# A change to a kernel

A Trainium2 kernel in raw Bass. Each change is traced through the code before it is run; then its result is given, and at the end why.

## The inputs

From the reference program:

~~~python
D_MODEL = 1024
BATCH = 1
SEQ = 256
DEPTH = 4
N_MIXERS = 3
Q_BLOCK = 128
RMS_EPS = 1e-6
SB_HEADS = 16
SB_HEAD_DIM = D_MODEL // SB_HEADS
S5_GROUP = 16
S5_GROUPS = D_MODEL // S5_GROUP
S5_STATE = 64
S5_DT_MIN = 1e-3
S5_DT_MAX = 1e-1
MLA_HEADS = 16
MLA_NOPE = 64
MLA_ROPE = 32
MLA_V = 64
MLA_Q_RANK = 384
MLA_KV_RANK = 256
ROPE_THETA = 10000.0
D_FF = 2816
N_EXPERTS = 8
TOP_K = 2
D_FF_EXPERT = 1408
N_SB = (DEPTH + 2) // 3
N_S5 = (DEPTH + 1) // 3
N_MLA = DEPTH // 3
N_DENSE = (DEPTH + 1) // 2
N_MOE = DEPTH // 2
kernel_name = 'hybrid_stickbreak_s5_mla_moe_trunk'
~~~

The reference program's inputs, by name, type and shape:

~~~text
x: float32 [1, 256, 1024]
norm_mix: float32 [4, 1024]
norm_ffn: float32 [4, 1024]
final_norm: float32 [1024]
sb_w_qkv: float32 [2, 1024, 3072]
sb_w_o: float32 [2, 1024, 1024]
s5_lambda_re: float32 [1, 64, 64]
s5_lambda_im: float32 [1, 64, 64]
s5_log_dt: float32 [1, 64]
s5_b_re: float32 [1, 64, 64, 16]
s5_b_im: float32 [1, 64, 64, 16]
s5_c_re: float32 [1, 64, 16, 64]
s5_c_im: float32 [1, 64, 16, 64]
s5_d: float32 [1, 1024]
s5_w_glu: float32 [1, 1024, 2048]
mla_w_in: float32 [1, 1024, 672]
mla_q_norm: float32 [1, 384]
mla_w_q_b: float32 [1, 384, 1536]
mla_kv_norm: float32 [1, 256]
mla_w_kv_b: float32 [1, 256, 2048]
mla_w_o: float32 [1, 1024, 1024]
ffn_w_gate_up: float32 [2, 1024, 5632]
ffn_w_down: float32 [2, 2816, 1024]
moe_w_router: float32 [2, 1024, 8]
moe_b_router: float32 [2, 8]
moe_w_gate_up: float32 [2, 8, 1024, 2816]
moe_w_down: float32 [2, 8, 1408, 1024]
~~~

## The kernel

This version passes the check below. Parts that the changes do not touch are left out, as marked.

~~~python
from contextlib import ExitStack
import numpy as np
import concourse.bass as bass
from concourse import mybir
F32 = mybir.dt.float32
F32R = mybir.dt.float32r
U32 = mybir.dt.uint32
I32 = mybir.dt.int32
ALU = mybir.AluOpType
ACT = mybir.ActivationFunctionType
AX = mybir.AxisListType
P = 128
D = 1024
L = 256
TT = L // P
KC = D // P
# ... lines 17 to 50 left out
    half = ROPE // 2
# ... lines 52 to 83 left out
def weight_pieces():
    pieces = []
    base = {}
# ... lines 87 to 97 left out
    def mark(name):
        base[name] = len(pieces)
    DCOLS = widths(D)
    def add_sb(a):
        mark(f"sb{a}")
        for i in range(3):
            add_cols("sb_w_qkv", (a,), D, [(i * D + c, w) for c, w in DCOLS])
        add_cols("sb_w_o", (a,), D, DCOLS)
# ... lines 106 to 115 left out
    for c0, cw in DCOLS:
# ... lines 117 to 120 left out
    for half in range(2):
        add_cols("mla_w_q_b", (0,), QR, [(half * 768, 768)])
        add_cols("mla_w_kv_b", (0,), KVR, [(half * 1024, 1024)])
    add_cols("mla_w_o", (0,), D, DCOLS)
# ... lines 125 to 127 left out
    return pieces, base
# ... lines 129 to 138 left out
def hybrid_trunk(nc, consts, gain_cols, w_all, x_in, norm_mix, norm_ffn, final_norm, lam_re_in, lam_im_in,
                 log_dt_in, s5_bc, s5_skip, mla_q_norm, mla_kv_norm, w_router,
                 b_router, moe_w_gate_up, moe_w_down, out):
    pieces, base = weight_pieces()
    DCOLS = widths(D)
# ... lines 144 to 147 left out
    with ExitStack() as ctx:
# ... lines 149 to 151 left out
        def sem(name):
            sems[name] = ctx.enter_context(nc.semaphore(name))
            return sems[name]
        PS = ctx.enter_context(nc.psum_tensor("PS", [P, 8, 512], F32))
# ... lines 156 to 200 left out
                    ("pp", [P, 2, 2, L], F32), ("y1", [P, 2, 512], F32), ("dd", [P, 2, P], F32), ("yt", [P, 2, L], F32),
                    ("sgl", [P, TT, W], F32), ("prod", [P, TT, W], F32),
                    ("pad_s5", [P, 3 * KB], F32),
                    ("decay", [P, 2, 4, L // 4], F32), ("kb", [P, 2, 4, P], F32), ("xx", [P, 2, 2, 4, L // 4], F32))
        s5g = s5m
        mo = stage(H, ("hh", [P, TT, D], F32R), ("hl", [P, TT, D], F32R),
                   ("gt", [P, D], F32), ("msg", [P, W], F32), ("mact", [P, W], F32),
                   ("mhi0", [P, W], F32R), ("mhi1", [P, W], F32R),
                   ("mlo0", [P, W], F32R), ("mlo1", [P, W], F32R),
                   ("pick", [P, TT, P], F32R), ("put", [P, TT, P], F32R),
                   ("yhi", [P, D], F32R), ("ylo", [P, D], F32R),
                   ("wr", [P, KC, NE], F32), ("wrh", [P, KC, NE], F32R), ("wrl", [P, KC, NE], F32R),
                   ("lg", [P, TT, NE], F32), ("top", [P, TT, NE], F32), ("topi", [P, TT, NE], U32),
                   ("topf", [P, TT, NE], F32), ("oh", [P, TT, 2, NE], F32), ("sel", [P, TT, NE], F32),
                   ("gw", [P, TT, 4], F32), ("route", [P, NE, 3, TT], F32), ("rb", [P, NE], F32), ("cmx", [P, 1], F32), ("lgt", [NE, L], F32),
                   ("cur", [P, 2, TT], F32), ("curg", [P, TT], F32), ("ysb", [P, D], F32),
                   ("rk", [P, TT, 2], F32), ("off", [P, TT, 2], F32), ("offi", [P, TT, 2], I32),
                   ("use", [P, TT, 2], F32), ("gy", [P, TT, 2], F32))
        h = mo["h"]
        fetched = stage(("pad_yg", [P, TT, D], F32), ("yg", [P, 2 * TT, D], F32))
        ov = stage(("pad_ov", [P, 8 * KB], F32), ("oT", [P, KC, P], F32), ("owg", [P, KC, P], F32),
                   ("owu", [P, KC, P], F32), ("owd", [P, D], F32), ("osilu", [P, P], F32), ("oact", [P, P], F32),
                   ("oy", [P, D], F32), ("opick", [P, TT, P], F32), ("oput", [P, TT, P], F32))
        ml = stage(("cn", [P, TT, QR + KVR + ROPE], F32), ("pad_ml", [P, 11 * KB - TT * (QR + KVR + ROPE)], F32),
                   ("mg", [P, QR + KVR], F32), ("pad_ml2", [P, 5 * KB - QR - KVR], F32),
                   ("kTm", [QH, HEADS, L], F32), ("vm", [P, TT, D], F32),
                   ("qt", [P, TT, HEADS // 2 * QH], F32), ("rt", [P, 4 * TT * HEADS // 2 * 16], F32),
                   ("pad_ml3", [P, 3 * KB], F32), ("st", [P, 12], F32), ("nm", [P, 4, 2], F32), ("mx", [P, 4, 2], F32),
                   ("sm", [P, HEADS, 2], F32), ("ri", [P, 2, 4], F32))
        mlb = stage(("qTm", [QH, HEADS, L], F32), ("pad_mlb", [P, 24 * KB], F32),
                    ("pb0", [P, 384], F32), ("pb1", [P, 384], F32), ("pb2", [P, 384], F32), ("pb3", [P, 384], F32),
                    ("pt0", [P, 384], F32), ("pt1", [P, 384], F32), ("ot", [P, 2, TT, 256], F32))
        ml.update({k: v for k, v in mlb.items()})
        tabs = nc.dram_tensor("s5_tables", [KC, P, SLOT], F32, kind="Internal").ap()
        y_mem = nc.dram_tensor("expert_rows", [(NE - 1) * P, D], F32, kind="Internal").ap()
        afd = nc.dram_tensor("s5_rows_af", [ST, 8, P], F32, kind="Internal").ap()
        raw_in = [sem(f"raw_in{i}") for i in range(RAW)]
        hi_done = sem("hi_done")
        lo_done = sem("lo_done")
        w_used = sem("w_used")
# ... lines 241 to 247 stand in the diff
        nrm_sq, nrm_ms, nrm_rs, nrm_h = sem("nrm_sq"), sem("nrm_ms"), sem("nrm_rs"), sem("nrm_h")
        nrm_tp, nrm_hi, nrm_lo = sem("nrm_tp"), sem("nrm_hi"), sem("nrm_lo")
        out_s = sem("out_s")
        CHAIN_V = [0]
        def split3(pe, o, st, mv, start, stop):
            (sh, sl), (mh, mlw) = st, mv
            pe.matmul(o, sh, mlw, start=start, stop=False, skip_group_check=True)
            pe.matmul(o, sl, mh, start=False, stop=False, skip_group_check=True)
            return pe.matmul(o, sh, mh, start=False, stop=stop, skip_group_check=True)
        def wpiece(p, k, w):
            v = [q[p % SPL][:, 0:k * w].rearrange("p (k w) -> p k w", k=k) for q in (whi, wlo)]
            return v[0], v[1]
        def at(pair, *ix):
            return pair[0][ix], pair[1][ix]
        TAB0 = base["s5"] + RAW - 1
        assert KC % RAW == 0
        def table(c):
            return raw[(TAB0 + c) % RAW]
        def table_in(eng, c):
            eng.wait_ge(raw_in[(TAB0 + c) % RAW], 16 * ((TAB0 + c) // RAW + 1))
        def psize(p0):
            return pieces[p0][3] // P * pieces[p0][5]
        def load_piece(sp, p0, de=0):
            if TAB0 <= p0 < base["moe0"]:
                sp.wait_ge(s5_o, p0 + 1 - TAB0 + KC - RAW)
            elif p0 >= RAW:
                sp.wait_ge(lo_done, p0 - RAW + 1 + MOE_PIECES * de)
            n = psize(p0)
            src = w_all[p0] if type(de) is int else \
                w_all[bass.ds(p0 + MOE_PIECES * de, 1)].rearrange("a p n -> (a p) n")
            sp.dma_start(raw[p0 % RAW][:, 0:n], src[:, 0:n]).then_inc(raw_in[p0 % RAW], 16)
        def split_hi(act, p0, de=0):
            if p0 >= NP:
                return
            n = psize(p0)
            act.wait_ge(raw_in[p0 % RAW], 16 * (p0 // RAW + 1 + (KC // RAW if p0 >= TAB0 else 0))
                        + 16 * (MOE_PIECES // RAW) * de)
            if p0 >= SPL:
                act.wait_ge(w_used, p0 - SPL + 1 + MOE_PIECES * de)
            act.activation(whi[p0 % SPL][:, 0:n], raw[p0 % RAW][:, 0:n], ACT.Copy).then_inc(hi_done, 1)
# ... lines 288 to 314 left out
        def sp_program(sp):
# ... lines 316 to 319 left out
            for p0 in range(base["s5"] + RAW - 1):
# ... lines 321 to 323 left out
                if p0 == base["sb0"] + 8 + SPL + RAW:
                    s5_taps_load(sp, 0)
                    s5_powers_load(sp, 0)
                if p0 == base["sb0"] + 9 + SPL + RAW:
                    s5_taps_store(sp, 0)
                    s5_taps_load(sp, 1)
                    s5_powers_store(sp, 0)
                    s5_powers_load(sp, 1)
                for c in range(1, KC):
                    if p0 == base["dense0"] + (ND["d", c - 3] if c >= 3 else ND["g", c - 1]) + SPL + RAW:
                        s5_powers_store(sp, c)
                        if c + 1 < KC:
                            s5_powers_load(sp, c + 1)
                    if p0 == base["dense0"] + ND["u", c - 1] + SPL + RAW:
                        s5_taps_store(sp, c)
                        if c + 1 < KC:
                            s5_taps_load(sp, c + 1)
            s5_loads(sp)
            for p0 in range(base["s5"] + RAW - 1, base["moe0"]):
                load_piece(sp, p0)
            sp.wait_ge(s5_o, KC)
            moe_loads(sp, 0)
            for p0 in range(base["mla"], base["moe1"]):
                load_piece(sp, p0)
            moe_loads(sp, 1)
            for t in range(TT):
                sp.wait_ge(nrm_h, TT * WHOLE[8] + t + 1)
                sp.dma_start(out[0].rearrange("(t p) d -> t p d", p=P)[t], h[:, t, :]).then_inc(out_s, 16)
            sp.wait_ge(out_s, 16 * TT)
        def moe_loads(sp, m):
            b = base[f"moe{m}"]
            with sp.Fori(0, NE) as e:
                for s in range(MOE_PIECES):
                    load_piece(sp, b + s, e)
        def x_ready(eng, n, t):
            if n == 0:
                eng.wait_ge(x_in_s[t], 16)
            else:
                eng.wait_ge(x_up, TT * (n - 1) + t + 1)
        STAGES = ["sb0", "dense0", "s5", "moe0", "mla", "dense1", "sb1", "moe1"]
        def held_back(n, count):
            return range(base[STAGES[n]] + SPL - count, base[STAGES[n]] + SPL) if 1 <= n < 8 else ()
        WHOLE = {2: 0, 3: 1, 7: 2, 8: 3}
# ... lines 367 to 374 stand in the diff
                    6: ((0, 0), (1, 0), (2, 0), (3, 0), (0, 1), (1, 1), (2, 1), (3, 1))}
        def chunk(n, k):
            bank, half = CHUNK_AT[n][k]
            return PS[:, bank, half * L:half * L + L]
        def gain_of(n, k):
            return gain_t[:, n * KC + k:n * KC + k + 1]
# ... lines 381 to 387 stand in the diff
                                     x[:, t, k * P:(k + 1) * P], ident)
                i.then_inc(nrm_tp, 1)
        def rows_sq(act, n):
            for t in range(TT):
                x_ready(act, n, t)
                act.activation(h[:, t, :], x[:, t, :], ACT.Square, accum_out=stat[:, 0, t:t + 1])\
                    .then_inc(nrm_sq, 1)
        def norm_act(act, n):
            if n not in WHOLE:
                if n == 0:
# ... lines 398 to 407 stand in the diff
                if n == 6:
                    split_hi(act, base["sb1"] + 1)
                rows_sq(act, n)
                for p0 in held_back(n, 1):
                    split_hi(act, p0)
                return
            rows_sq(act, n)
            for p0 in held_back(n, 2 if n == 2 else 1):
                split_hi(act, p0)
            if n == 8:
                return
            if n in (3, 7):
                act.wait_ge(m_wr, 32 * (n // 4 + 1))
                act.activation(mo["wrh"][:], mo["wr"][:], ACT.Copy).then_inc(m_hi, 1)
            for j in range(4):
                act.wait_ge(nrm_tp, TP0[n] + j + 1)
                if n == 2:
                    act.activation(s5m["hTf"][:, 2 * j:2 * j + 2, :].rearrange("p k l -> p (k l)"), PS[:, j, :],
                                   ACT.Copy).then_inc(nrm_hi, 1)
                else:
                    act.activation(hT_hi[:, 2 * j:2 * j + 2, :].rearrange("p k l -> p (k l)"), PS[:, j, :],
                                   ACT.Copy).then_inc(nrm_hi, 1)
        def mean_sq(dve, n):
            for t in range(TT):
                dve.wait_ge(nrm_sq, TT * n + t + 1)
                dve.tensor_scalar(stat[:, 1, t:t + 1], stat[:, 0, t:t + 1], 1.0 / D, EPS, ALU.mult, ALU.add)\
                    .then_inc(nrm_ms, 1)
        def norm_dve(dve, n):
            if n not in WHOLE:
                for k in range(KC):
                    dve.wait_ge(nrm_hi, TP0[n] + k + 1)
                    dve.scalar_tensor_tensor(out=hT_lo[:, k, :], in0=chunk(n, k), scalar=gain_of(n, k),
                                             in1=hT_hi[:, k, :].bitcast(F32), op0=ALU.mult, op1=ALU.subtract)\
                        .then_inc(nrm_lo, 1)
                if n == 0:
                    split_first_lo(dve)
                mean_sq(dve, n)
                if n in (0, 6):
                    for t in range(TT):
                        dve.wait_ge(nrm_rs, TT * n + t + 1)
                        dve.tensor_scalar(RS_DIAG[:, t, :], ident, stat[:, 2, t:t + 1], None, ALU.mult)\
# ... lines 449 to 453 left out
            for t in range(TT):
                dve.wait_ge(nrm_rs, TT * n + t + 1)
                if t == 0:
                    dve.wait_ge(gain_in, 16 * (WHOLE[n] + 1))
# ... lines 458 to 463 left out
            for j in range(4 if n not in (2, 8) else 0):
                dve.wait_ge(nrm_hi, TP0[n] + j + 1)
                v = slice(2 * j, 2 * j + 2)
                dve.tensor_tensor(hT_lo[:, v, :].rearrange("p k l -> p (k l)"), PS[:, j, :],
                                  hT_hi[:, v, :].rearrange("p k l -> p (k l)").bitcast(F32), ALU.subtract)\
                    .then_inc(nrm_lo, 1)
# ... lines 470 to 472 left out
        def norm_pool(pool, n):
# ... lines 474 to 479 left out
            if n in (2, 7):
                pool.wait_ge(nrm_h, TT * (WHOLE[n] + 1))
                pool.dma_start(gain[:], gain_src(n + 1)).then_inc(gain_in, 16)
        def gain_after_sb(pool, a, n):
            pool.wait_ge(at_q, PAIRS * (a + 1))
            pool.wait_ge(at_k, PAIRS * (a + 1))
            pool.dma_start(gain[:], gain_src(n)).then_inc(gain_in, 16)
        def keep_warm(pe, bank, count):
            for _ in range(count):
                pe.matmul(PS[:, bank, :], ident, cst[:, C_IOTA:C_IOTA + 512], start=True, stop=True,
                          skip_group_check=True)
        WARM_BANK = (None, 7, 0, 4, 0, 7, 0, 7, None)
        def norm_pe(pe, n):
            if n == 0:
                pe.wait_ge(cst_in, 16)
                for t in range(TT):
                    pe.wait_ge(x_in_s[t], 16)
                    for k in range(KC):
                        bank = CHUNK_AT[0][k][0]
                        i = pe.transpose(PS[:, bank, t * P:(t + 1) * P], x[:, t, k * P:(k + 1) * P], ident)
                        if t == TT - 1:
                            i.then_inc(nrm_tp, 1)
                return
            if n == 4:
                keep_warm(pe, WARM_BANK[n], 4)
                for t in range(TT):
                    x_ready(pe, n, t)
                turn_x(pe, n, range(KC))
                return
            if n == 3:
                pe.wait_ge(s5_pr, 2)
            keep_warm(pe, WARM_BANK[n], 4)
            for t in range(TT):
                pe.wait_ge(nrm_h, TT * WHOLE[n] + t + 1)
                for k in range(KC):
                    o = (k % 2) * L + t * P
                    i = pe.transpose(PS[:, k // 2, o:o + P], h[:, t, k * P:(k + 1) * P], ident)
                    if t == TT - 1 and k % 2:
                        i.then_inc(nrm_tp, 1)
            keep_warm(pe, 7, 2)
        def hT_ready(pe, n, k=KC - 1):
            pe.wait_ge(nrm_lo, LO0[n] + (k // 2 if n in WHOLE else k) + 1)
# ... lines 522 to 528 stand in the diff
                piece_ready(pe, p)
                wp = wpiece(p, KC, w)
                for t in range(TT):
                    for k in range(KC):
                        if i == 0 and t == 0:
# ... lines 534 to 542 stand in the diff
                dve.wait_ge(w_used, b0 + i + 1)
                for t in range(TT):
# ... lines 545 to 552 stand in the diff
                        between()
        def proj_act(act, b0):
            for i in range(len(DCOLS) - 1):
                split_hi(act, b0 + i + SPL)
        at_q, at_k, at_va, at_vd = sem("at_q"), sem("at_k"), sem("at_va"), sem("at_vd")
        at_z, at_self, at_l, at_sp, at_m = (sem("at_z"), sem("at_self"), sem("at_l"),
                                                sem("at_sp"), sem("at_m"))
        at_c, at_w, at_wm, at_pv, at_oh, at_ol = (sem("at_c"), sem("at_w"), sem("at_wm"), sem("at_pv"),
                                                  sem("at_oh"), sem("at_ol"))
        NB = D // P
        QT, KT, VV = att["qT"], att["kT"], att["vv"]
        AZ, SP_, PW = [att["az0"], att["az1"]], [att["sp0"], att["sp1"]], [att["pw0"], att["pw1"]]
        QKB = ((4, 5, 6), (7, 2, 3))
        QKW = [w // P for _, w in DCOLS]
        def qk_bank(n, c):
            return PS[:, QKB[n % 2][c], 0:L]
        def zpair(i):
            return PS[:, 2 * (i % 3):2 * (i % 3) + 2, 0:384]
        RS_DIAG, RS_ROW = att["az0"][:, :, 0:P], gain[:, 0:L]
        def first_columns(pe, p, norm):
            wp = wpiece(p, KC, W)
            def part(c, ks):
                for k in ks:
                    last = split3(pe, qk_bank(0, c), at(wp, slice(None), k, slice(c * P, (c + 1) * P)),
                                  at((hT_hi, hT_lo), slice(None), k, slice(None)), k == 0, k == KC - 1)
                return last
            if norm == 0:
                hT_ready(pe, norm)
                pe.wait_ge(first_lo, 1)
                for c in range(QKW[0]):
                    part(c, range(4))
# ... lines 584 to 595 stand in the diff
                        hT_ready(pe, norm, k)
                    last = part(c, (k,))
            last.then_inc(w_used, 1)
            if norm == 0:
                pe.wait_ge(cst2_in, 16)
            for t in range(TT):
                pe.wait_ge(rs_diag, 2 * (norm // 6) + t + 1)
                last = pe.matmul(PS[:, 0, t * P:(t + 1) * P], ones, RS_DIAG[:, t, :], start=(t == 0), stop=(t == TT - 1),
                                 skip_group_check=True)
            last.then_inc(rs_bc, 1)
        def sb_pe(pe, a, n):
            b0 = base[f"sb{a}"]
            norm = n
            for s in range(2):
                for i, (c0, w) in enumerate(DCOLS):
                    p = b0 + 3 * s + i
                    wp = wpiece(p, KC, w)
                    n = 3 * s + i
                    if n == 0:
                        first_columns(pe, p, norm)
                        continue
                    piece_ready(pe, p)
                    if n in (2, 3, 4):
                        pe.wait_ge(at_q, NB * a + sum(QKW[:n - 1]))
                    elif n == 5:
                        pe.wait_ge(at_k, NB * a + QKW[0])
                    for c in range(w // P):
                        for k in range(KC):
                            last = split3(pe, qk_bank(n, c), at(wp, slice(None), k, slice(c * P, (c + 1) * P)),
                                          at((hT_hi, hT_lo), slice(None), k, slice(None)), k == 0, k == KC - 1)
                    last.then_inc(w_used, 1)
            for i, (c0, w) in enumerate(DCOLS):
                p = b0 + 6 + i
                piece_ready(pe, p)
                wp = wpiece(p, KC, w)
                if i == 1:
                    pe.wait_ge(at_k, NB * (a + 1))
                if i == 2:
                    pe.wait_ge(at_va, 3 * a + 1)
                    pe.wait_ge(at_vd, 3 * a + 1)
                for t in range(TT):
# ... lines 637 to 640 left out
                last.then_inc(w_used, 1)
# ... lines 642 to 693 left out
            proj_pe(pe, b0 + 9, lambda k: pe.wait_ge(at_ol, PAIRS * a + k + 1), norm + 1)
        def sb_act(act, a, n):
            b0 = base[f"sb{a}"]
            for i, (c0, w) in enumerate(DCOLS):
# ... lines 698 to 701 left out
            for i, (c0, w) in enumerate(DCOLS):
                act.wait_ge(w_used, b0 + 6 + i + 1)
# ... lines 704 to 729 left out
        def sb_dve(dve, a, n):
            b0 = base[f"sb{a}"]
            def link(ins):
                CHAIN_V[0] += 1
                ins.then_inc(chain_v, 1)
# ... lines 735 to 737 left out
            for i, (c0, w) in enumerate(DCOLS):
                dve.wait_ge(w_used, b0 + i + 1)
# ... lines 740 to 744 left out
            for i, (c0, w) in enumerate(DCOLS):
                dve.wait_ge(w_used, b0 + 3 + i + 1)
# ... lines 747 to 750 left out
            for i, (c0, w) in enumerate(DCOLS):
                dve.wait_ge(w_used, b0 + 6 + i + 1)
# ... lines 753 to 764 left out
                    dve.wait_ge(at_oh, PAIRS * a + k + 1)
                    dve.tensor_tensor(hT_lo[:, k, :], PS[:, 6 + k % 2, 0:L], hT_hi[:, k, :].bitcast(F32),
                                      ALU.subtract).then_inc(at_ol, 1)
                if a == 0 and i >= 2:
                    s5_turns_dve(dve, i - 2)
            if a == 0:
                s5_taps_dve(dve, 0)
                proj_dve(dve, b0 + 9, lambda: s5_powers_dve(dve, 0))
            else:
                proj_dve(dve, b0 + 9)
        def sb_pool(pool, a, n):
            def strict(t):
                for j in range(2):
                    v = t[:, j, :].rearrange("p (c q) -> p c q", q=P)[:, 0:3:2, :]
                    last = pool.affine_select(out=v, in_=v, compare_op=ALU.is_gt, fill=0.0, base=0,
                                              pattern=[[0, 2], [1, P]], channel_multiplier=-1)
                return last
            for i in range(PAIRS + 1):
                if i < PAIRS:
                    pool.wait_ge(at_sp, PAIRS * a + i + 1)
                    strict(SP_[i % 2]).then_inc(at_m, 1)
                if i >= 1:
                    pool.wait_ge(at_w, PAIRS * a + i)
                    strict(PW[(i - 1) % 2]).then_inc(at_wm, 1)
        f_silu, f_mul, f_tp, f_hi, f_lo = sem("f_silu"), sem("f_mul"), sem("f_tp"), sem("f_hi"), sem("f_lo")
        f_down = sem("f_down")
        JD = len(GU_D)
        AHI, ALO = [ff["ahi0"], ff["ahi1"]], [ff["alo0"], ff["alo1"]]
        def numbered(n):
            return {key: s for s, key in enumerate(ffn_order(n))}
        ND, NX = numbered(JD), numbered(len(GU_E))
        def turn_at(j):
            return (4 if j == 1 else 2) * 512
        def dense_pe(pe, f, n):
            b0 = base[f"dense{f}"]
            def gate_or_up(kind, j):
                p, w = b0 + ND[kind, j], GU_D[j][1]
                piece_ready(pe, p)
                wp = wpiece(p, KC, w)
                bank = 0 if kind == "g" else 2
                by_chunk = kind == "g" and j == 0
# ... lines 806 to 812 stand in the diff
                                  at((hT_hi, hT_lo), slice(None), k, slice(t * P, (t + 1) * P)),
                                  at(wp, slice(None), k, slice(None)), k == 0, k == KC - 1)
                last.then_inc(w_used, 1)
            def last_downs():
                for half in range(2):
                    for t in range(TT):
                        for i in (JD - 2, JD - 1):
                            p, kc = b0 + ND["d", i], GU_D[i][1] // P
                            if half == 0 and t == 0:
                                piece_ready(pe, p)
                                pe.wait_ge(f_lo, JD * f + i + 1)
                            wp = wpiece(p, kc, D)
                            for c in range(kc):
                                s = slice(c * L + t * P, c * L + (t + 1) * P)
                                last = split3(pe, PS[:, 4 + 2 * t + half, :], (AHI[i % 2][:, s], ALO[i % 2][:, s]),
                                              at(wp, slice(None), c, slice(half * 512, half * 512 + 512)),
                                              False, i == JD - 1 and c == kc - 1)
                            if half == 1 and t == TT - 1:
# ... lines 831 to 839 stand in the diff
                        pe.wait_ge(f_silu, JD * f + j)
                    gate_or_up("g", j)
                if 1 <= j <= JD:
                    pe.wait_ge(f_mul, JD * f + j)
                    for c in range(GU_D[j - 1][1] // P):
                        for t in range(TT):
                            o = turn_at(j) + c * L + t * P
                            last = pe.transpose(psf[:, o:o + P], ff["act"][:, t, c * P:(c + 1) * P], ident)
                    last.then_inc(f_tp, 1)
                if j == JD + 1:
                    last_downs()
                elif 2 <= j < JD:
                    i = j - 2
                    p, kc = b0 + ND["d", i], GU_D[i][1] // P
                    piece_ready(pe, p)
                    pe.wait_ge(f_lo, JD * f + i + 1)
                    wp = wpiece(p, kc, D)
                    for t in range(TT):
                        for half in range(2):
                            for c in range(kc):
                                s = slice(c * L + t * P, c * L + (t + 1) * P)
                                last = split3(pe, PS[:, 4 + 2 * t + half, :], (AHI[i % 2][:, s], ALO[i % 2][:, s]),
                                              at(wp, slice(None), c, slice(half * 512, half * 512 + 512)),
                                              i == 0 and c == 0, False)
                    last.then_inc(w_used, 1)
                if j < JD:
                    if j >= 2:
                        pe.wait_ge(f_lo, JD * f + j)
                    gate_or_up("u", j)
        def dense_act(act, f, n):
            b0 = base[f"dense{f}"]
            for j in range(JD + 2):
                if j < JD:
                    p, w = b0 + ND["g", j], GU_D[j][1]
                    act.wait_ge(w_used, p + 1)
                    if j >= 1:
                        act.wait_ge(f_mul, JD * f + j)
                    else:
                        act.wait_ge(nrm_rs, TT * (n + 1))
                    for t in range(TT):
                        i = act.activation(ff["sg"][:, t, 0:w], PS[:, t, 0:w], ACT.Silu, scale=stat[:, 2, t:t + 1])
# ... lines 881 to 885 left out
                    act.activation(AHI[(j - 1) % 2][:, 0:m], psf[:, turn_at(j):turn_at(j) + m], ACT.Copy)\
                        .then_inc(f_hi, 1)
                if 2 <= j < JD:
                    split_hi(act, b0 + ND["d", j - 2] + SPL)
                if j < JD:
                    split_hi(act, b0 + ND["u", j] + SPL)
        def dense_dve(dve, f, n):
            b0 = base[f"dense{f}"]
            for j in range(JD + 2):
                if 1 <= j <= JD:
                    m = GU_D[j - 1][1] // P * L
                    if j < JD:
                        split_lo(dve, b0 + ND["g", j] + SPL)
                    dve.wait_ge(f_hi, JD * f + j)
                    dve.tensor_tensor(ALO[(j - 1) % 2][:, 0:m], psf[:, turn_at(j):turn_at(j) + m],
                                      AHI[(j - 1) % 2][:, 0:m].bitcast(F32), ALU.subtract).then_inc(f_lo, 1)
                elif j == 0:
                    split_lo(dve, b0 + ND["g", j] + SPL)
                if 2 <= j < JD:
                    split_lo(dve, b0 + ND["d", j - 2] + SPL)
                if j < JD:
                    if f == 0 and j + 1 < KC:
                        s5_powers_dve(dve, j + 1)
                    p, w = b0 + ND["u", j], GU_D[j][1]
                    dve.wait_ge(w_used, p + 1)
                    dve.wait_ge(f_silu, JD * f + j + 1)
                    for t in range(TT):
                        i = dve.scalar_tensor_tensor(out=ff["act"][:, t, 0:w], in0=PS[:, 2 + t, 0:w],
                                                     scalar=stat[:, 2, t:t + 1], in1=ff["sg"][:, t, 0:w],
                                                     op0=ALU.mult, op1=ALU.mult)
                    i.then_inc(f_mul, 1)
                    split_lo(dve, p + SPL)
                    if f == 0 and j + 1 < KC:
                        s5_taps_dve(dve, j + 1)
            for half in range(2):
                c = slice(half * 512, half * 512 + 512)
                for t in range(TT):
                    if (half, t) == (1, TT - 1):
                        dve.wait_ge(w_used, b0 + 3 * JD)
                    else:
                        dve.wait_ge(f_down, 3 * f + 2 * half + t + 1)
# ... lines 927 to 934 stand in the diff
        s5_pa, s5_gp, s5_gd, s5_dec = sem("s5_pa"), sem("s5_gp"), sem("s5_gd"), sem("s5_dec")
        s5_gw, s5_ww, s5_cn = sem("s5_gw"), sem("s5_ww"), sem("s5_cn")
        s5_tw = [sem("s5_tw0"), sem("s5_tw1")]
        s5_in, s5_m, s5_x, s5_o, s5_y1, s5_k, s5_ke, s5_dd = (
            sem("s5_in"), sem("s5_m"), sem("s5_x"), sem("s5_o"), sem("s5_y1"), sem("s5_k"), sem("s5_ke"), sem("s5_dd"))
        s5_cv, s5_ac, s5_ge, s5_yh, s5_yl, s5_sg, s5_pr = (
            sem("s5_cv"), sem("s5_ac"), sem("s5_ge"), sem("s5_yh"), sem("s5_yl"), sem("s5_sg"), sem("s5_pr"))
        T_G, T_W, T_B, T_R = slice(0, 1280), slice(1280, 2304), slice(2304, 2560), slice(2560, 3072)
        def tab_g(c):
            return table(c)[:, T_G].rearrange("p (r q i o) -> p r q i o", r=4, q=2, i=5)
        def tab_b(c):
            return table(c)[:, T_B].rearrange("p (r q o) -> p r q o", r=4, q=2)
        def tab_w(c):
            return table(c)[:, T_W].rearrange("p (n q s) -> p n q s", n=4, q=2)
        def tab_r(c):
            return table(c)[:, T_R].rearrange("p (a l) -> p a l", a=2)
        R = setup["r_w"]
        r_dtb = setup["r_dt"][:].rearrange("t (g a) -> t g a", a=1).to_broadcast([ST, 2, SS])
        def row(i):
            return R[:, i, :]
        def row2(i):
            return R[:, i, :].rearrange("t (g p) -> t g p", g=2)
        LRDT, ANG, KK, RED, TMP, ABS, A_RE, A_IM, DEN, MAG, CO, SI, F_RE, F_IM = range(14)
        RG = [0]
        def glink(pool, ins):
            RG[0] += 1
            ins.then_inc(chain_g, 1)
            pool.wait_ge(chain_g, RG[0])
        def s5_setup_pool(pool):
            pool.dma_start(setup["r_lr"][:], lam_re_in[0].rearrange("(t g) p -> t (g p)", g=2)).then_inc(s5_ld, 16)
            pool.dma_start(setup["r_li"][:], lam_im_in[0].rearrange("(t g) p -> t (g p)", g=2)).then_inc(s5_ld, 16)
            pool.dma_start(setup["r_ldt"][:], log_dt_in[0].rearrange("(t g) -> t g", g=2)).then_inc(s5_ld, 16)
        def s5_setup_pool2(pool):
            lr, li = setup["r_lr"], setup["r_li"]
            g2 = lambda t: t[:].rearrange("t (g p) -> t g p", g=2)
            pool.wait_ge(cst_in, 16)
            pool.wait_ge(s5_a, 1)
            glink(pool, pool.tensor_tensor(row2(LRDT), g2(lr), r_dtb, ALU.mult))
            glink(pool, pool.tensor_tensor(row2(ANG), g2(li), r_dtb, ALU.mult))
            magic = float(1.5 * 2 ** 23)
            glink(pool, pool.tensor_scalar(row(TMP), row(ANG), 1.0 / TWO_PI, None, ALU.mult))
# ... lines 976 to 1033 left out
        def s5_turns_dve(dve, part):
# ... lines 1035 to 1039 left out
            def link(ins):
                k[0] += 1
                ins.then_inc(chain_v, 1)
# ... lines 1043 to 1051 left out
            if part == 0:
# ... lines 1053 to 1064 left out
            elif part == 1:
# ... lines 1066 to 1069 left out
            else:
                c_, s_ = (ff["ta_c"], ff["ta_s"]) if part < 5 else (ff["tb_c"], ff["tb_s"])
                n = 2 ** ((part - 2) % 3)
# ... lines 1073 to 1084 left out
                if part < 7:
# ... lines 1086 to 1146 left out
        def s5_powers_dve(dve, c):
            k = [CHAIN_V[0]]
            def link(ins):
                k[0] += 1
                ins.then_inc(chain_v, 1)
# ... lines 1152 to 1173 left out
        def s5_taps_dve(dve, c):
            k = [CHAIN_V[0]]
            def link(ins):
                k[0] += 1
                ins.then_inc(chain_v, 1)
# ... lines 1179 to 1194 left out
        def s5_pe(pe):
# ... lines 1196 to 1260 left out
            b0 = base["s5"]
            for i, (c0, w) in enumerate(DCOLS):
                for q in range(2):
# ... lines 1264 to 1275 left out
                    last.then_inc(w_used, 1)
        def s5_act(act):
# ... lines 1278 to 1307 left out
            b0 = base["s5"]
            for i, (c0, w) in enumerate(DCOLS):
                split_hi(act, b0 + 2 * i + SPL)
                act.wait_ge(w_used, b0 + 2 * i + 2)
# ... lines 1312 to 1315 left out
                if i < len(DCOLS) - 1:
                    split_hi(act, b0 + 2 * i + 1 + SPL)
        def s5_dve(dve):
            vk = [CHAIN_V[0]]
            def mark(ins):
                vk[0] += 1
                ins.then_inc(chain_v, 1)
# ... lines 1323 to 1361 left out
            def link(ins):
                dve.wait_ge(chain_v, mark(ins))
            b0 = base["s5"]
            for i, (c0, w) in enumerate(DCOLS):
                if i < len(DCOLS) - 1:
# ... lines 1367 to 1372 left out
                for t in range(TT):
                    ins = dve.tensor_tensor(x[:, t, c0:c0 + w], x[:, t, c0:c0 + w], s5g["prod"][:, t, 0:w], ALU.add)
                    if i == len(DCOLS) - 1:
                        ins.then_inc(x_up, 1)
                if i < len(DCOLS) - 1:
                    link(ins)
# ... lines 1379 to 1403 left out
        def s5_loads(sp):
            for c in range(KC):
# ... lines 1406 to 1408 left out
                if c < RAW:
                    sp.wait_ge(lo_done, base["s5"] + c)
# ... lines 1411 to 1443 left out
        def moe_split(m, e, s):
            b = base[f"moe{m}"]
            return (b + MOE_PIECES * e + s, 0) if type(e) is int else (b + s, e)
        def moe_pe(pe, m, n):
# ... lines 1448 to 1496 left out
            def expert(e, first, last_e, par):
                g = NE * m + e
                def gate_or_up(kind, j):
# ... lines 1500 to 1507 left out
                    last.then_inc(w_used, 1)
# ... lines 1509 to 1515 left out
                def down(j, between=None):
# ... lines 1517 to 1536 left out
                    last.then_inc(w_used, 1)
# ... lines 1538 to 1567 left out
        def moe_act(act, m, n):
# ... lines 1569 to 1581 left out
            def expert(e, first, last_e, par):
# ... lines 1583 to 1586 left out
                def used(kind, j):
                    p, de = moe_split(m, e, NX[kind, j])
                    act.wait_ge(w_used, p + 1 + MOE_PIECES * de)
# ... lines 1590 to 1636 left out
        def moe_dve(dve, m, n):
            mk = [CHAIN_V[0]]
            def link(ins):
                mk[0] += 1
                ins.then_inc(chain_v, 1)
# ... lines 1642 to 1730 left out
            def expert(e, first, last_e, par):
# ... lines 1732 to 1740 left out
                for j in range(JE):
# ... lines 1742 to 1748 left out
                    dve.wait_ge(w_used, p + 1 + MOE_PIECES * de)
# ... lines 1750 to 1792 left out
            for t in range(TT):
                dve.sem_inc(x_up, 1)
        def moe_pool(pool, m, n):
            for t in range(TT):
                x_ready(pool, n, t)
# ... lines 1798 to 1928 left out
        def mla_pool(pool):
            for t in range(TT):
                x_ready(pool, 4, t)
# ... lines 1932 to 1939 left out
        def mla_pe(pe):
            b0 = base["mla"]
            for q, w in enumerate((QR, KVR + ROPE)):
# ... lines 1943 to 1951 left out
                last.then_inc(w_used, 1)
# ... lines 1953 to 1962 left out
            for i in range(2):
# ... lines 1964 to 1978 left out
                last.then_inc(w_used, 1)
# ... lines 1980 to 2001 left out
                last.then_inc(w_used, 1)
# ... lines 2003 to 2062 left out
        def mla_act(act):
            b0 = base["mla"]
            act.wait_ge(nrm_sq, TT * 5)
            for q, w in enumerate((QR, KVR)):
                act.wait_ge(w_used, b0 + q + 1)
# ... lines 2068 to 2077 left out
            for i in range(2):
                act.wait_ge(w_used, b0 + 3 + 2 * i)
# ... lines 2080 to 2088 left out
                act.wait_ge(w_used, b0 + 4 + 2 * i)
# ... lines 2090 to 2095 left out
            for i in range(HEADS + 5):
                if i < HEADS:
# ... lines 2098 to 2101 left out
                    for t, (c, w) in enumerate(((0, P), (P, L))):
                        ins = act.activation(pb[:, c:c + w], PS[:, i % 3, c:c + w], ACT.Exp,
                                             bias=ml["nm"][:, i % 4, t:t + 1], scale=MLA_SCALE,
                                             accum_out=ml["sm"][:, i, t:t + 1])
                    ins.then_inc(l_p, 1)
# ... lines 2107 to 2113 left out
        def mla_dve(dve):
            b0 = base["mla"]
            st = ml["st"]
            k = [CHAIN_V[0]]
            def link(ins):
                k[0] += 1
                ins.then_inc(chain_v, 1)
# ... lines 2121 to 2162 left out
            for i in range(2):
                dve.wait_ge(w_used, b0 + 3 + 2 * i)
# ... lines 2165 to 2179 left out
                dve.wait_ge(w_used, b0 + 4 + 2 * i)
# ... lines 2181 to 2333 left out
~~~

## The check

Each version is built for the chip and then run in the instruction-level simulator with its race detector on. The run must end, and the outputs must be finite and agree with the reference within bounds. A version can fail by a data race, a semaphore race, a deadlock, NaN or inf, wrong values, a read of memory that it has not written, or a refusal by the build. The simulator fills memory that was never written with NaN and refuses most reads of bytes that still belong to an earlier tile.

## Change 1, to the kernel above

~~~diff
--- before.py
+++ after.py
@@ -241,7 +241,7 @@
         x_in_s = [sem(f"x_in{t}") for t in range(TT)]
         cst_in, cst2_in, cols_in = sem("cst_in"), sem("cst2_in"), sem("cols_in")
         gain_in = sem("gain_in")
-        x_up, x_most = sem("x_up"), sem("x_most")
+        x_up = sem("x_up")
         first_hi, first_lo = sem("first_hi"), sem("first_lo")
         rs_diag, rs_bc = sem("rs_diag"), sem("rs_bc")
         chain_v, chain_g = sem("chain_v"), sem("chain_g")
@@ -367,8 +367,7 @@
         TURNS = [8, 8, 4, 4, 8, 8, 8, 4]
         TP0 = [sum(TURNS[:n]) for n in range(8)]
         LO0 = [TP0[n] - (4 if n > 2 else 0) for n in range(8)]
-        MOST = {1: 1, 2: 2, 5: 3, 6: 4, 7: 5}
-        AFTER_PROJ = ((6, 0), (7, 0), (2, 0), (3, 0), (6, 1), (7, 1), (4, 0), (5, 0))
+        AFTER_PROJ = ((6, 0), (7, 0), (2, 0), (3, 0), (4, 0), (5, 0), (6, 1), (7, 1))
         CHUNK_AT = {0: ((0, 0), (1, 0), (2, 0), (3, 0), (7, 0), (4, 0), (5, 0), (6, 0)),
                     1: AFTER_PROJ, 5: AFTER_PROJ,
                     4: ((4, 0), (5, 0), (6, 0), (7, 0), (2, 0), (3, 0), (4, 1), (5, 1)),
@@ -381,7 +380,7 @@
         def turn_x(pe, n, ks):
             for k in ks:
                 bank, half = CHUNK_AT[n][k]
-                if half and n in (4, 6):
+                if half:
                     pe.wait_ge(nrm_lo, LO0[n] + CHUNK_AT[n].index((bank, 0)) + 1)
                 for t in range(TT):
                     i = pe.transpose(PS[:, bank, half * L + t * P:half * L + (t + 1) * P],
@@ -398,10 +397,6 @@
                     act.wait_ge(cols_in, 16)
                 for k in range(KC):
                     act.wait_ge(nrm_tp, TP0[n] + k + 1)
-                    if k == 0 and n in (1, 5):
-                        act.wait_ge(w_used, base[STAGES[n]])
-                    if n in (1, 5) and CHUNK_AT[n][k][1]:
-                        act.wait_ge(nrm_lo, LO0[n] + k - 4 + 1)
                     act.activation(hT_hi[:, k, :], chunk(n, k), ACT.Copy, scale=gain_of(n, k)).then_inc(nrm_hi, 1)
                 if n == 0:
                     split_first_hi(act)
@@ -522,7 +517,7 @@
         def late_turns(pe, n):
             for t in range(TT):
                 x_ready(pe, n, t)
-            turn_x(pe, n, range(4, KC) if n == 6 else range(6, KC))
+            turn_x(pe, n, range(KC))
         def proj_pe(pe, b0, ready, n):
             for i, (c0, w) in enumerate(DCOLS):
                 p = b0 + i
@@ -534,9 +529,6 @@
                             ready(k)
                         last = split3(pe, PS[:, 2 * i + t, 0:w], at((hT_hi, hT_lo), slice(None), k, slice(t * P, (t + 1) * P)),
                                       at(wp, slice(None), k, slice(None)), k == 0, k == KC - 1)
-                    if i == len(DCOLS) - 1 and t == 0 and n not in WHOLE:
-                        pe.wait_ge(x_most, MOST[n])
-                        turn_x(pe, n, range(6))
                 last.then_inc(w_used, 1)
         def proj_dve(dve, b0, between=None):
             for i, (c0, w) in enumerate(DCOLS):
@@ -545,8 +537,6 @@
                     ins = dve.tensor_tensor(x[:, t, c0:c0 + w], x[:, t, c0:c0 + w], PS[:, 2 * i + t, 0:w], ALU.add)
                     if i == len(DCOLS) - 1:
                         ins.then_inc(x_up, 1)
-                    elif i == len(DCOLS) - 2 and t == TT - 1:
-                        ins.then_inc(x_most, 1)
                 if i < len(DCOLS) - 2:
                     split_lo(dve, b0 + i + SPL)
                     if between:
@@ -584,12 +574,10 @@
                 piece_ready(pe, p)
             else:
                 piece_ready(pe, p)
+                late_turns(pe, norm)
                 hT_ready(pe, norm, 3)
-                part(0, range(4))
-                x_ready(pe, norm, 0)
-                part(1, range(4))
-                late_turns(pe, norm)
-                part(2, range(4))
+                for c in range(QKW[0]):
+                    part(c, range(4))
             for c in range(QKW[0]):
                 for k in range(4, KC):
                     if c == 0:
@@ -806,7 +794,7 @@
                 for t, k in [(t, k) for k in range(KC) for t in range(TT)] if by_chunk else \
                         [(t, k) for t in range(TT) for k in range(KC)]:
                     if by_chunk and t == 0:
-                        if k == 2:
+                        if k == 0:
                             late_turns(pe, n)
                         hT_ready(pe, n, k)
                     last = split3(pe, PS[:, bank + t, 0:w],
@@ -831,9 +819,6 @@
                                 last.then_inc(w_used, 1)
                         if (half, t) != (1, TT - 1):
                             last.then_inc(f_down, 1)
-                        if (half, t) == (1, 0) and n + 1 == 6:
-                            pe.wait_ge(x_most, MOST[6])
-                            turn_x(pe, 6, range(4))
             for j in range(JD + 2):
                 if j < JD:
                     if j >= 1:
@@ -927,8 +912,6 @@
                     i = dve.tensor_tensor(x[:, t, c], x[:, t, c], PS[:, 4 + 2 * t + half, :], ALU.add)
                     if half == 1:
                         i.then_inc(x_up, 1)
-                    elif t == TT - 1:
-                        i.then_inc(x_most, 1)
         s5_ld, s5_a, s5_g, s5_rows, s5_parT, s5_parE = (sem("s5_ld"), sem("s5_a"), sem("s5_g"), sem("s5_rows"),
                                                         sem("s5_parT"), sem("s5_parE"))
         s5_rd, s5_af, s5_bs = sem("s5_rd"), sem("s5_af"), [sem("s5_bs0"), sem("s5_bs1")]
~~~

### Trace

1. Hunks in order.
 - Semaphore `x_most` is dropped; `x_up` stays.
 - `MOST` is dropped. `AFTER_PROJ` puts (4,0),(5,0) at k=4,5 and (6,1),(7,1) at k=6,7 (n=1 and 5).
 - `turn_x`: the `nrm_lo` wait applies to every second-half chunk, not only n 4 and 6.
 - `norm_act`: two waits go, one on `w_used` at k=0 and one on `nrm_lo` for half-1 chunks, both for n 1 and 5.
 - `late_turns` turns all eight chunks.
 - `proj_pe`: the early `turn_x(pe, n, range(6))` and its `x_most` wait go.
 - `proj_dve`: the `x_most` increment goes.
 - `first_columns`: `late_turns` moves ahead of every matmul.
 - dense gate j=0: `late_turns` is called at k=0 instead of k=2.
 - `last_downs`: early turns for n=6 go.
 - `dense_dve`: the `x_most` increment goes.

2. Are all chunks turned exactly once? n=1: `proj_pe` turns none, and gate j=0 at k=0, t=0 calls `late_turns(pe, 1)`, giving chunks 0..7 and 8 increments of `nrm_tp`. n=5 is the same through dense1. n=6: `last_downs` turns none and `first_columns` turns 8. n=0 and n=4 go through `norm_pe`, untouched. `TURNS` = [8,8,4,4,8,8,8,4] gives `TP0` = 0,8,16,20,24,32,40,48, so ACT's wait for chunk 0 of n=1 is 9 and of n=5 is 33. The counts agree.

3. Is the `nrm_lo` threshold right for the new order? For n=1, k=6: (6,1), `index((6,0))` is 0, wait `LO0[1]`+1 = 9. k=7: (7,1), index 1, wait 10. DVE raised 8 in n=0, and its first n=1 subtract makes 9. For n=5, `LO0[5]` = 32-4 = 28; raised before it are 8+8+0+4+8 = 28. The n=2 pass has no `nrm_lo`, by `4 if n not in (2, 8) else 0`. Waits 29 and 30 mean chunks 0 and 1 of n=5.

4. PSUM collision on bank 6 or 7? The Trainium skill's PSUM page says different columns of one bank and quadrant still collide, reads included. PE writes bank 6 half 1 only after `nrm_lo` 9. That increment comes from DVE's read of bank 6 half 0, itself behind `nrm_hi` 9, so ACT's read is over too. ACT next reads bank 6 at k=6 after `nrm_tp` 15, raised by the transpose for t=1. DVE follows at `nrm_hi` 15. After k=6 PE turns k=7 into bank 7, not 6. The removed ACT wait guarded ACT's k=4 read of bank 6 against DVE's k=0 read when both halves had been turned beforehand; PE's own wait now covers that.

5. The other banks for n=1. The projection writes `PS[:, 2*i+t]`, banks 0..5 for three pieces. DVE adds them into x; only the last piece (banks 4,5) raises `x_up`. `late_turns` waits `x_up` 1 and 2 before its first transpose, so reads of banks 2, 3, 4, 5 are complete, and the gate's banks 0 and 1 too. Banks 6 and 7 were last read in the visible code by DVE's `PS[:, 6 + k % 2, 0:L]` subtract under `at_ol`, and PE consumes `ready(k)` for every k in the i=0 piece. The new turns into banks 6 and 7 come later than the old ones, so these banks gain slack.

6. Is `hT_hi` overwritten while the projection still reads it, now that `act.wait_ge(w_used, base[STAGES[n]])` is gone? ACT writes chunk 0 after `nrm_tp` 9. That transpose follows PE's wait on `x_up` 2; `x_up` comes from DVE after `dve.wait_ge(w_used, b0 + i + 1)` with i=2, the final projection piece. All projection matmuls had finished. The tensor engine page also gives matmuls completing in program order. So the removed wait is implied. DVE's `hT_lo` writes come after `nrm_hi`, and DVE has itself passed that `w_used` wait.

7. Does the gate wait on something that waits on it? PE: `piece_ready(p)`, `x_up`, turns 0..5 without a semaphore, then `nrm_lo` 9. ACT serves chunk 0 on `nrm_tp` 9 and DVE on `nrm_hi` 9; neither needs a gate matmul. Could the split of piece `dense0`+0 sit behind the norm in DVE? `split_hi(act, base["sb1"] + 1)` beside a held-back piece at +SPL-1 suggests SPL=3, so `proj_dve` at i=0 splits b0+9+3 = dense0+0 before the norm. `piece_ready` also preceded `late_turns` before the change, with chunks 6 and 7 needed to finish DVE's k loop, so the dependence is not a new one. No cycle.

8. Gate order at dense j=0: pairs (t=0,k=0), (t=1,k=0), and so on. `late_turns` runs at k=0, before `start=True` opens banks 0 and 1. No transpose falls inside the open groups, and chunks live in banks 2..7. `hT_ready(pe, 1, k)` waits 8+k+1, through 16 at k=7. Up j=0 writes banks 2 and 3 afterwards, when chunks 2 and 3 have been read. The act turn at j=1 uses bank 4 on, after chunk 4 and 5 reads. Downs reach banks 6 and 7 later still.

9. n=6. `late_turns` waits `x_up` 11 and 12. DVE's last dense1 adds of banks 4..7 precede them, and PE had waited `f_silu`, `f_mul` and `f_lo`, which free banks 0..3. Chunks 0..3 go to banks 0..3; chunk 4 at (0,1) waits `nrm_lo` 36+1, where 36 = 28+8. Chunk 7 waits 40. Then `hT_ready(6,3)` waits 40, already met. `part(0..2, range(4))` opens banks 4, 5, 6, and k=4..7 resumes them; no other matmul enters those banks between. The `ones` matmul into bank 0 follows `hT_ready(pe, 6, 7)`, so chunks 0 and 4 have been read. Next columns use banks 7, 2, 3, free by the same wait. ACT's overwrite of `hT_hi` follows `x_up` 12, which needs `w_used` for all 3*JD dense pieces.

10. Does any surviving line use `x_most` or `MOST`? Every printed use is in the diff. The keys 2 and 7 have no printed reader, and lines such as 458 to 463 and 474 to 479 are left out, so a stray name there cannot be excluded. `keep_warm` on bank 7 for n=1 has no printed caller either.

11. Is x stable during the transposes? The next writer is DVE at the end of the dense stage or of the sb1 projection, behind `f_down` or `w_used`, which PE raises after the turns. `rows_sq` writes `h` after its own `x_ready`, as before.

12. Weighing: the change serialises the turns behind the whole residual update. The riskiest new access is PE's transpose into bank 6 half 1 at n=1 and 5; `if half: pe.wait_ge(nrm_lo, ...)` with thresholds 9 and 29 closes it. The removed ACT wait is implied by `x_up`. No fault is found in the printed lines; what remains is a hidden use of a deleted name. The forecast is a pass.

Verdict before the run: it passes the check (chance of passing: 95 in 100).

### Result

The version passed the check. It also gave the right result on a Trainium2 chip.

## Why change 1 passed

A near version failed with a data race:

~~~text
PsumBankConflict: PSUM bank conflict (core 0): Activation READ(PS) and the earlier PE WRITE(PS) both use PSUM bank 6, partitions 0-31, and nothing orders them: the earlier instruction is PE instruction #819 and engine Activation is only synchronized with PE instructions through #811.
Prior Instruction I-6286 :  PE Matmult out=[dt.float32@PS_set+3456:[[4096, 128], [1, 128]]] in=[dt.float32@cst_set:[[1092, 128], [1, 128]], dt.float32@x_set+1536:[[2048, 128], [1, 128]]] start_tensor_calc=True stop_tensor_calc=True is_transpose=True tile_size=(128, 128) tile_position=(0, 0)  update:S[nrm_tp]++1
[cut]
~~~

From that version to this one (the hunks that bear on the fault; 4 others are left out):

~~~diff
--- before.py
+++ after.py
@@ -368,6 +368,5 @@
         TP0 = [sum(TURNS[:n]) for n in range(8)]
         LO0 = [TP0[n] - (4 if n > 2 else 0) for n in range(8)]
-        MOST = {1: 1, 2: 2, 5: 3, 6: 4, 7: 5}
-        AFTER_PROJ = ((6, 0), (7, 0), (2, 0), (3, 0), (6, 1), (7, 1), (4, 0), (5, 0))
+        AFTER_PROJ = ((6, 0), (7, 0), (2, 0), (3, 0), (4, 0), (5, 0), (6, 1), (7, 1))
         CHUNK_AT = {0: ((0, 0), (1, 0), (2, 0), (3, 0), (7, 0), (4, 0), (5, 0), (6, 0)),
                     1: AFTER_PROJ, 5: AFTER_PROJ,
@@ -382,5 +381,5 @@
             for k in ks:
                 bank, half = CHUNK_AT[n][k]
-                if half and n in (4, 6):
+                if half:
                     pe.wait_ge(nrm_lo, LO0[n] + CHUNK_AT[n].index((bank, 0)) + 1)
                 for t in range(TT):
@@ -399,8 +398,4 @@
                 for k in range(KC):
                     act.wait_ge(nrm_tp, TP0[n] + k + 1)
-                    if k == 0 and n in (1, 5):
-                        act.wait_ge(w_used, base[STAGES[n]])
-                    if n in (1, 5) and CHUNK_AT[n][k][1]:
-                        act.wait_ge(nrm_lo, LO0[n] + k - 4 + 1)
                     act.activation(hT_hi[:, k, :], chunk(n, k), ACT.Copy, scale=gain_of(n, k)).then_inc(nrm_hi, 1)
                 if n == 0:
~~~

The fragile place is the second use of banks 6 and 7 at n=1 and 5. `turn_x` now guards it with `if half:` and `pe.wait_ge(nrm_lo, ...)`: 9 for (6,1) at n=1. DVE raises 9 after its own read of (6,0), itself behind ACT's `nrm_hi` 9, so both readers are done.

The near version had `if half and n in (4, 6)`, so PE did not wait. Its message names a write at PS+3456 = 6*512 + 256 + 128, so bank 6, half 1, t=1. The source x+1536 = 1024 + 4*128 is chunk 4, which the old `AFTER_PROJ` put at (6,1). ACT was synchronised through #811. With two transposes per chunk, #819 is four chunks later, so the reader is likely ACT's Copy of chunk 0 at (6,0), probably at n=1.

In the first kernel `act.wait_ge(w_used, base[STAGES[n]])` covered this, because chunks 0 to 5 were turned before the last projection piece raised `w_used`. With all turns after it, that wait orders none of them.

The rule is in the message and the PSUM page: two engines may not use one bank and quadrant unordered, even at different columns. The new order, (6,1) and (7,1) last, only adds slack; the old order with the wait is not run.

The trace in hindsight. The forecast was right. Step 4 decided it: bank 6 half 1 is written only after `nrm_lo` 9, which implies both reads of half 0. Step 3's thresholds recount correctly (9 and 10 at n=1, 29 and 30 at n=5), as do step 9's 37 and 40. Step 6 rightly shows that the removed `w_used` wait is implied for `hT_hi`; it leaves out that wait's second role, ordering ACT behind early turns in bank 6. Step 7 rested on a guessed SPL=3 and step 10 on left-out lines; the result settles both doubts, the possible cycle and the hidden use of a deleted name.

To carry over. When transposes move from before a semaphore increment to after it, recheck every wait on that semaphore that kept a reader of the same PSUM bank apart. Where one bank holds two chunks and the readers of the first half are not held back until both are written, the writer of the second half needs a wait on the last reader of the first.
